# A change to a kernel

A Trainium2 kernel in raw Bass. Each change is traced through the code before it is run; then its result is given, and at the end why.

## The inputs

From the reference program:

~~~python
D_MODEL = 1024
BATCH = 1
SEQ = 512
DEPTH = 1
DEC_BATCH = 8
DEC_SEQ = 4
PAST_LEN = 4096
PAGE_SIZE = 128
W_POOL = D_MODEL // 2
POOL_WINDOWS = (2, 4, 8, 16)
N_POOL_GROUPS = len(POOL_WINDOWS)
POOL_GC = W_POOL // N_POOL_GROUPS
POOL_HIST = max(POOL_WINDOWS) - 1
W_SGU = D_MODEL // 2
SGU_HEADS = 4
SGU_HC = W_SGU // SGU_HEADS
CHUNK = 128
W_CONV = D_MODEL // 2
CONV_WIDTH = 31
CONV_HIST = CONV_WIDTH - 1
N_BRANCH = 3
IN_COLS = W_POOL + 2 * W_SGU + 2 * W_CONV + N_BRANCH * D_MODEL
N_GROUPS = 4
EXPERTS_PER_GROUP = 8
N_EXPERTS = N_GROUPS * EXPERTS_PER_GROUP
TOP_K_INNER = 2
D_EXPERT = D_MODEL // 2
MOE_BLOCK = 128
EPS = 1e-6
kernel_name = 'hybrid_pool_sgu_conv_hmoe_step'
_drawn_inputs = setup_inputs
def setup_inputs(seed: int = 0) -> dict:
    key = jax.random.key(seed)
    ks = jax.random.split(key, 32)
    f32 = jnp.float32
    def nrm(k, shape, scale):
        return jax.random.normal(k, shape, f32) * scale
    L = DEPTH
    return {
        'x_prompt': nrm(ks[0], (BATCH, SEQ, D_MODEL), 1.0),
        'x_sample': nrm(ks[1], (DEC_BATCH, DEC_SEQ, D_MODEL), 1.0),
        'state_pool': nrm(ks[2], (L, DEC_BATCH, POOL_HIST, W_POOL), 1.0),
        'state_conv': nrm(ks[3], (L, DEC_BATCH, CONV_HIST, W_CONV), 0.5),
        'mix_norm_g': 1.0 + nrm(ks[4], (L, D_MODEL), 0.05),
        'w_in': nrm(ks[5], (L, D_MODEL, IN_COLS), D_MODEL ** -0.5),
        'pool_w': nrm(ks[6], (L, N_POOL_GROUPS, POOL_GC, POOL_GC), POOL_GC ** -0.5),
        'pool_scale': 1.0 + nrm(ks[7], (L, W_POOL), 0.1),
        'sgu_norm_g': 1.0 + nrm(ks[8], (L, W_SGU), 0.05),
        'sgu_norm_b': nrm(ks[9], (L, W_SGU), 0.02),
        'sgu_w': nrm(ks[10], (L, SGU_HEADS, CHUNK, CHUNK), CHUNK ** -0.5),
        'sgu_b': 1.0 + nrm(ks[11], (L, SGU_HEADS, CHUNK), 0.1),
        'conv_w': nrm(ks[12], (L, CONV_WIDTH, W_CONV), CONV_WIDTH ** -0.5),
        'conv_b': nrm(ks[13], (L, W_CONV), 0.02),
        'conv_norm_g': 1.0 + nrm(ks[14], (L, W_CONV), 0.05),
        'conv_norm_b': nrm(ks[15], (L, W_CONV), 0.02),
        'w_branch_pool': nrm(ks[16], (L, W_POOL, D_MODEL), W_POOL ** -0.5),
        'w_branch_sgu': nrm(ks[17], (L, W_SGU, D_MODEL), W_SGU ** -0.5),
        'w_branch_conv': nrm(ks[18], (L, W_CONV, D_MODEL), W_CONV ** -0.5),
        'w_out': nrm(ks[19], (L, D_MODEL, D_MODEL), D_MODEL ** -0.5),
        'ffn_norm_g': 1.0 + nrm(ks[20], (L, D_MODEL), 0.05),
        'w_group': nrm(ks[21], (L, D_MODEL, N_GROUPS), D_MODEL ** -0.5),
        'b_group': nrm(ks[22], (L, N_GROUPS), 0.01),
        'w_router': nrm(ks[23], (L, D_MODEL, N_EXPERTS), D_MODEL ** -0.5),
        'b_router': nrm(ks[24], (L, N_EXPERTS), 0.01),
        'w_gate_e': nrm(ks[25], (L, N_EXPERTS, D_MODEL, D_EXPERT), D_MODEL ** -0.5),
        'w_up_e': nrm(ks[26], (L, N_EXPERTS, D_MODEL, D_EXPERT), D_MODEL ** -0.5),
        'w_down_e': nrm(ks[27], (L, N_EXPERTS, D_EXPERT, D_MODEL), D_EXPERT ** -0.5),
        'final_norm_g': 1.0 + nrm(ks[28], (D_MODEL,), 0.05),
    }
def setup_inputs(seed=0):
    import zlib
    import numpy as np
    out = dict(_drawn_inputs(seed))
    spreads = {}
    factors = {'b_router': 4.28}
    for name, (base, spread) in spreads.items():
        noise = np.random.default_rng([zlib.crc32(name.encode()), seed]).standard_normal(out[name].shape)
        drawn = base * np.exp(spread * noise) if base else spread * noise
        out[name] = __import__('jax').numpy.asarray(drawn.astype(out[name].dtype))
    for name, factor in factors.items():
        out[name] = (out[name] * factor).astype(out[name].dtype)
    return out
~~~

## The kernel

This version passes the check below. Parts that the changes do not touch are left out, as marked.

~~~python
from contextlib import ExitStack
import concourse.bass as bass
import concourse.mybir as mybir
import numpy as np
from concourse.alu_op_type import AluOpType as ALU
F32 = mybir.dt.float32
F32R = mybir.dt.float32r
I32 = mybir.dt.int32
ACT = mybir.ActivationFunctionType
AX = mybir.AxisListType.X
P = 128
D = 1024
KD = D // P
W = 512
KW = W // P
SEQ = 512
NSEQ, STEP = 8, 4
NS = NSEQ * STEP
T = SEQ + NS
HT = T // 2
NCH = SEQ // P + 1
PH, CH = 15, 30
TAPS = 31
WINDOWS = (2, 4, 8, 16)
NG, EPG, NE = 4, 8, 32
DE = 512
CAP = 64
MAXB = T // CAP
NOVF = (2 * T - 1) // CAP
NBLK = NE + NOVF
EPS = 1e-6
OFF = 8192.0
PEXT = PH + SEQ + NSEQ * (PH + STEP)
CEXT = CH + SEQ + NSEQ * (CH + STEP)
IN_COLS = W * 5 + 3 * D
def chunk_rows(c):
    return P if c < NCH - 1 else NS
def _columns(parts):
    at, out = 0, {}
    for name, n in parts:
        out[name] = slice(at, at + n)
        at += n
    return out, at
CONST, NCONST = _columns([
# ... lines 45 to 73 left out
def build(nc, d, out):
    ctx = ExitStack()
    with ctx:
        program(nc, d, out, ctx)
def program(nc, d, out, ctx):
    def sb(name, shape, dt=F32):
        return ctx.enter_context(nc.sbuf_tensor(name, shape, dt))
    def next_place():
        return (nc.sbuf_base + 31) // 32 * 32
    def over(name, shape, dt, tensor_at, first=0):
        return nc.alloc_sbuf_tensor_at(name, shape, dt, offset=tensor_at + 4 * first)
    def sem(name):
        return ctx.enter_context(nc.semaphore(name))
# ... lines 87 to 101 left out
    row_a = sb("row_a", [P, T])
    router = sb("router", [P, KD, NG + NE])
    router_b = sb("router_b", [P, NG + NE])
    stat = sb("stat", [P, 112])
# ... lines 106 to 109 left out
    ps = ctx.enter_context(nc.psum_tensor("ps", [P, 8, 512], F32))
# ... lines 111 to 124 left out
    SPARE = (3 * KW * T + 4736) // 2
# ... lines 126 to 137 left out
    xT = xx[:, 0:KD * T].rearrange("p (k t) -> p k t", t=T)
# ... lines 139 to 151 left out
    at = [0]
    def scratch(*shape):
        n = int(np.prod(shape))
        v = mid[:, at[0]:at[0] + n]
        at[0] += n
        assert at[0] <= 4736
        if len(shape) == 2:
            v = v.rearrange("p (a b) -> p a b", b=shape[1])
        return v
# ... lines 161 to 168 left out
    ident = const["ident"]
    MG, PSC, CB, CG, CNB, TAP, FG = 0, 8, 12, 16, 20, 24, 24 + 4 * TAPS
    xn2_dram = nc.dram_tensor("xn2_rows", (T, D), F32, kind="Internal").ap()
    y_dram = nc.dram_tensor("expert_rows", (T * 2 * 2, W), F32, kind="Internal").ap()
    def slot(r):
        return ps[:, 2 * r:2 * r + 2, 0:HT]
    def slot_flat(r, n=T):
        return ps[:, 2 * r:2 * r + 2, :].rearrange("p b n -> p (b n)")[:, 0:n]
    def halves(v):
        return v.rearrange("p (b n) -> p b n", b=2)
    def y_place(c):
        if c < 4:
            return gu0[:].rearrange("p m k f -> p (m k f)")[:, c * 2 * D:(c + 1) * 2 * D]
        return slot1[:, 0:2 * D]
    def halves_at(t, q):
        return t[:, bass.ds(q, 1)].rearrange("p a (b n) -> p (a b) n", b=2)
    logits = scratch(NCH, NG + NE)
# ... lines 186 to 207 left out
    both = scratch(5, 2 * NCH)
# ... lines 209 to 221 left out
    product = sem("product")
    act_took = sem("act_took")
    dve_took = sem("dve_took")
# ... lines 225 to 288 left out
    N_SETUP = KD + 4
    A_SETUP, D_SETUP = KD + 3, KD + 1
    N_PROJ, A_PROJ = N_SETUP + 16, A_SETUP + 16
    N_V, A_V = N_PROJ + NCH, A_PROJ + NCH
    N_G0, A_G0 = N_V + 4, A_V + 4
    N_S, A_S, D_S = N_G0 + 11, A_G0 + 2 + KW, D_SETUP + 5 + KW
    NJ = D // (2 * P)
    N_D1, A_D1, D_D1 = N_S + 8 * (NJ - 1), A_S + 4 * (NJ - 1), D_S + 4 * (NJ - 1)
    N_D2, D_D2 = N_D1 + 6, D_D1 + 6
    N_B, A_B, D_B = N_D2 + 16, A_D1 + 8, D_D2 + 8
    N_O, D_O = N_B + 2 * NCH, D_B + 2 * NCH
    N_T, A_T, D_T = N_O + KD, A_B + KD // 2, D_O + KD // 2
    N_L = N_T + 2
    w_in = d["w_in"][0]
    proj_cols = [3 * W, 3 * W + 256, 4 * W, 4 * W + 256, 0, 256, W, W + 256, 2 * W, 2 * W + 256]
    def gate_pair(b, j):
        return w_in[:, 5 * W + b * D + j * 256:][:, 0:256]
    def branch_pair(b, j):
        return d[("w_branch_pool", "w_branch_sgu", "w_branch_conv")[b]][0][:, j * 256:(j + 1) * 256]
    pairs = [w_in[:, c:c + 256] for c in proj_cols] + [gate_pair(b, 0) for b in range(2)]
    for j in range(NJ):
        pairs += [branch_pair(b, j) for b in range(2)]
        if j + 1 < NJ:
            pairs += [gate_pair(b, j + 1) for b in range(2)]
    for i in range(NJ // 2):
        pairs += [gate_pair(2, 2 * i + c) for c in range(2)] + [branch_pair(2, 2 * i + c) for c in range(2)]
    pairs += [d["w_out"][0][:, j * 256:(j + 1) * 256] for j in range(4)]
    FIRST_G0, FIRST_D1, FIRST_D2 = 10, 12, 12 + 4 * NJ - 2
    FIRST_OUT = len(pairs) - 4
    LATE_TAPS = 3
    EARLY_TAPS = TAPS - LATE_TAPS * (NJ - 1)
    FINAL_ORDER = (0, 1, 2, 3, 4)
    def expert_gu(m, e):
        w = d["w_gate_e" if m == 0 else "w_up_e"][0]
        return w[bass.ds(e, 1)].rearrange("e (h p c) f -> p (e h) (c f)", h=2, c=4)
    def expert_dn(e):
        return d["w_down_e"][0][bass.ds(e, 1)].rearrange("e (h p c) n -> p (e h) (c n)", h=2, c=2)
    @block.sync
    def _(sp):
        for c in range(NCH):
            src = d["x_prompt"][0][c * P:(c + 1) * P] if c < NCH - 1 else d["x_sample"].rearrange("b i n -> (b i) n")
            sp.dma_start(x[0:chunk_rows(c), c], src).then_inc(x_loaded[c], 16)
        sp.dma_start(cst[:], d["shape_constants"]).then_inc(const_loaded, 16)
        sp.dma_start(param_rows[0:124, 0], d["conv_w"][0].rearrange("k (q c) -> (k q) c", c=P)).then_inc(param_loaded, 16)
        for first, name in ((MG, "mix_norm_g"), (PSC, "pool_scale"), (CB, "conv_b"), (CG, "conv_norm_g"),
                            (CNB, "conv_norm_b"), (24, "ffn_norm_g")):
            rows = d[name][0].rearrange("(k c) -> k c", c=P)
            sp.dma_start(param_rows[first:first + rows.shape[0], 1], rows).then_inc(param_loaded, 16)
        for n in range(2):
            sp.dma_start(wring[n], pairs[n].rearrange("(k p) n -> p k n", p=P)).then_inc(wring_loaded[n], 16)
        for a in range(2):
            sp.dma_start(conv_rows[0:120, a], d["state_conv"][0][4 * a:4 * a + 4].rearrange("b i c -> (b i) c")).then_inc(rows_loaded, 16)
        sp.dma_start(pool_rows[0:120], d["state_pool"][0].rearrange("b i c -> (b i) c")).then_inc(rows_loaded, 16)
        sp.dma_start(sgu_w_rows, d["sgu_w"][0].rearrange("h t s -> t h s")).then_inc(rows_loaded, 16)
        sp.wait_ge(zeroed, 1)
        for b in range(NSEQ):
            for h in range(KW):
                sp.dma_start(step_w[b * STEP:(b + 1) * STEP, h, b * STEP:(b + 1) * STEP],
                             d["sgu_w"][0][h, 0:STEP, 0:STEP].rearrange("t s -> s t")).then_inc(step_loaded, 16)
        late = [
# ... lines 349 to 351 left out
            (bias_rows[:], d["sgu_b"][0].partition_broadcast(P)),
            (router[:, :, 0:NG], d["w_group"][0].rearrange("(k p) n -> p k n", p=P)),
            (router[:, :, NG:], d["w_router"][0].rearrange("(k p) n -> p k n", p=P)),
            (router_b[:, 0:NG], d["b_group"][0].partition_broadcast(P)),
            (router_b[:, NG:], d["b_router"][0].partition_broadcast(P)),
        ]
        for dst, src in late:
# ... lines 359 to 361 left out
        for n in range(2, len(pairs)):
            if n == FIRST_D1 + 2:
# ... lines 364 to 368 left out
                for b in range(NSEQ):
                    r = slice(b * STEP, (b + 1) * STEP)
                    sp.dma_start(out["pool_sample"][0][b, PH - STEP:PH], states[r, 1]).then_inc(states_stored, 16)
                    sp.dma_start(out["conv_sample"][0][b, CH - STEP:CH], states[r, 3]).then_inc(states_stored, 16)
# ... lines 373 to 377 left out
            sp.wait_ge(low_ready, n - 1)
            rows = pairs[n].rearrange("(k p) n -> p k n", p=P)
            sp.dma_start(wring[n % 2][:, 0:rows.shape[1]], rows).then_inc(wring_loaded[n % 2], 16)
        def load_gate_up(e, s, m):
            rows = gu[s][:, m].rearrange("p (h c) f -> p h (c f)", h=2)
            sp.dma_start(rows, expert_gu(m, e)).then_inc(gu_loaded[s], 16)
        def load_down(e, s):
            sp.dma_start(dn[s].rearrange("p (h c) n -> p h (c n)", h=2), expert_dn(e)).then_inc(dn_loaded[s], 16)
# ... lines 386 to 403 left out
        def load_expert(e, s, after):
            sp.wait_ge(gu_done, after)
            for m in range(2):
                load_gate_up(e, s, m)
            sp.wait_ge(dn_done, after)
            load_down(e, s)
# ... lines 410 to 427 left out
        for c in (4, 0, 1, 2, 3):
            n = chunk_rows(c)
            sp.dma_start(y_place(c)[0:n], y_rows[c * P:c * P + n]).then_inc(y_loaded[c], 16)
        for i, c in enumerate(FINAL_ORDER):
            sp.wait_ge(final_done, i + 1)
            n = chunk_rows(c)
            dst = out["y_prompt"][0][c * P:(c + 1) * P] if c < NCH - 1 else out["y_sample"].rearrange("b i n -> (b i) n")
            sp.dma_start(dst, x[0:n, c]).then_inc(outs_stored, 16)
        sp.wait_ge(outs_stored, 16 * (1 + NCH))
        sp.wait_ge(states_stored, 16 * (4 + 2 * NSEQ))
    @block.tensor
    def _(pe):
        pe.wait_ge(const_loaded, 16)
        pe.wait_ge(param_loaded, 16 * 7)
        pe.transpose(ps[:, 6, 0:124], param_rows[0:124, 0], ident[0:124, 0:124])
        pe.transpose(ps[:, 6, 124:124 + 32], param_rows[0:32, 1], ident[0:32, 0:32]).then_inc(product, 1)
        pe.wait_ge(x_normed, NCH)
        for k in range(KD):
# ... lines 446 to 449 left out
            for c in range(NCH):
                n = chunk_rows(c)
                last = pe.transpose(ps[:, 2 * (k % 4) + c // 4, (c % 4) * P:(c % 4) * P + n],
                                    x[0:n, c, k * P:(k + 1) * P], ident[0:n, 0:n])
            last.then_inc(product, 1)
        pe.wait_ge(rows_loaded, 16 * 4)
# ... lines 456 to 468 left out
        def column_tiles(s, rhs, kt, r, c):
            high, low = rhs
            for k in range(kt):
                for w, parts in ((w_high[s], (high, low)), (w_low[s], (high,))):
                    for half in range(2):
                        for part in parts:
                            last = pe.matmul(ps[:, 2 * r + half, 0:HT], w[:, k, c * P:(c + 1) * P],
                                             part[:, k, half * HT:(half + 1) * HT],
                                             start=(k == 0 and len(parts) == 2 and part is high),
                                             stop=(k == kt - 1 and len(parts) == 1))
            return last
# ... lines 480 to 490 left out
        def token_chunks(lhs, w, s):
            for c in range(NCH):
                n = chunk_rows(c)
                for k in range(KD):
                    last = pe.matmul(ps[0:n, c, s * 256:(s + 1) * 256], lhs[:, k, c * P:c * P + n], w[:, k],
                                     start=(k == 0), stop=(k == KD - 1))
                if s == 1:
                    last.then_inc(product, 1)
            if s == 0:
                last.then_inc(half_rows, 1)
        def token_chunks(lhs, s, tiles_ready=None):
            high, low = lhs
            for c in range(NCH):
                n = chunk_rows(c)
                for k in range(KD):
                    if c == 0 and k >= KD - 2 and tiles_ready is not None:
                        pe.wait_ge(tiles_ready, k + 1)
                    for part, w in ((high, w_high[s]), (high, w_low[s]), (low, w_high[s])):
                        last = pe.matmul(ps[0:n, c, s * 256:(s + 1) * 256], part[:, k, c * P:c * P + n], w[:, k],
                                         start=(k == 0 and part is high and w is w_high[s]),
                                         stop=(k == KD - 1 and part is low))
                if s == 1:
                    last.then_inc(product, 1)
            if s == 0:
                last.then_inc(half_rows, 1)
# ... lines 516 to 519 left out
        for g in range(4):
# ... lines 521 to 524 left out
            column_tiles(g // 2, xs, KD, (g + 3) % 4, g % 2).then_inc(product, 1)
        for n, (rows, prompt, sample) in enumerate([
            (PH, lambda q: proj[:, 8 + q, SEQ - PH:SEQ], lambda q: proj[:, 8 + q, SEQ:T]),
            (CH, lambda q: cext[:, q, SEQ:SEQ + CH], lambda q: proj[:, q, SEQ:T]),
        ]):
# ... lines 530 to 533 left out
            for q in range(KW):
                pe.transpose(ps[0:rows, bank, q * P:(q + 1) * P], prompt(q), ident)
                last = pe.transpose(ps[0:NS, bank + 1, q * P:(q + 1) * P], sample(q), ident)
            last.then_inc(product, 1)
        pe.wait_ge(act_took, A_G0)
# ... lines 539 to 554 left out
        for g in range(KW):
            r = (g + 2) % 4
            pe.wait_ge(dve_took, D_SETUP + g + 2)
            for half in range(2):
                last = pe.matmul(ps[:, 2 * r + half, 0:HT], pool_w[:, g], pool_d[:, g, half * HT:(half + 1) * HT],
                                 start=True, stop=True)
            last.then_inc(product, 1)
        def branches(i, first_slot):
            for b in range(4):
# ... lines 564 to 569 left out
                elif b < 3:
                    pe.wait_ge(act_took, A_D1 - 2 + b)
                else:
                    pe.wait_ge(dve_took, D_D1 + 1)
                column_tiles(b // 2, (y_high[b // 2], y_low[b // 2]), KW, (first_slot + b) % 4, b % 2).then_inc(product, 1)
        def channel_sum(r, src):
            for half in range(2):
                for q in range(KW):
                    last = pe.matmul(ps[:, 2 * r + half, 0:HT], const["ones"], src[:, q, half * HT:(half + 1) * HT],
                                     start=(q == 0), stop=(q == KW - 1))
            last.then_inc(product, 1)
# ... lines 581 to 589 left out
        pe.wait_ge(act_took, A_D1 - 3)
        channel_sum(0, yc)
        branches(NJ - 1, 1)
        pe.wait_ge(squared, KW)
        pe.wait_ge(dve_took, D_D1 + 2)
        channel_sum(1, squares)
        with pe.Fori(0, NJ // 2) as i:
            for g in range(4):
                if g % 2 == 0:
                    pe.wait_ge(low_ready, i * 4 + (FIRST_D2 + g // 2 + 1))
                pe.wait_ge(dve_took, i * 4 + (D_D2 - 3 + g))
                column_tiles(g // 2, xs, KD, (g + 2) % 4, g % 2).then_inc(product, 1)
            pe.wait_ge(conv_low, KW)
            for b in range(4):
                if b % 2 == 0:
                    pe.wait_ge(low_ready, i * 4 + (FIRST_D2 + 2 + b // 2 + 1))
                pe.wait_ge(act_took, i * 4 + (A_D1 + b + 1))
                column_tiles(b // 2, (y_high[2], y_low[2]), KW, (b + 2) % 4, b % 2).then_inc(product, 1)
        pe.wait_ge(merged_low, KD - 2)
        with pe.Fori(0, 2) as i:
            for s in range(2):
                pe.wait_ge(low_ready, i * 2 + (FIRST_OUT + s + 1))
                if s == 0:
                    pe.wait_ge(dve_took, i * NCH + D_B)
                token_chunks((m_high, m_low), s, merged_low)
        def logit_part(k):
            pe.wait_ge(*((act_took, A_B + k // 2 + 1) if k % 2 == 0 else (dve_took, D_O + k // 2 + 1)))
            for half in range(2):
                last = pe.matmul(ps[0:NG + NE, 6 + half, 0:HT], router[:, k], xT[:, k, half * HT:(half + 1) * HT],
                                 start=(k == 0), stop=(k == KD - 1))
            return last
        for k in range(KD):
            pe.wait_ge(dve_took, D_B + NCH + min(2 * k + 2, NCH) if k < 3 else D_O)
            if k >= 3:
                pe.wait_ge(*((act_took, A_B + (k - 3) // 2 + 1) if k % 2 == 1 else (dve_took, D_O + (k - 3 + 1) // 2)))
            for c in range(NCH):
                n = chunk_rows(c)
                last = pe.transpose(ps[:, 2 * (k % 3) + c // 4, (c % 4) * P:(c % 4) * P + n],
                                    x[0:n, c, k * P:(k + 1) * P], ident[0:n, 0:n])
            last.then_inc(product, 1)
            if k >= 1:
                logit_part(k - 1)
        logit_part(KD - 1).then_inc(product, 1)
        pe.wait_ge(dve_took, D_T + 1)
        for c in range(NCH):
            n = chunk_rows(c)
            last = pe.transpose(ps[0:n, 0, c * (NG + NE):(c + 1) * (NG + NE)], row_a[0:NG + NE, c * P:c * P + n],
                                ident[0:NG + NE, 0:NG + NE])
        last.then_inc(product, 1)
        pe.wait_ge(chosen, 1)
        pe.matmul(ps[:, 2, 0:NCH * NE], const["before"], chosen_mask.rearrange("p c e -> p (c e)"), start=True, stop=True)
        pe.matmul(ps[:, 3, 0:NCH * NE], const["ones"], chosen_mask.rearrange("p c e -> p (c e)"),
                  start=True, stop=True).then_inc(product, 1)
        pe.wait_ge(tables_in, 1)
        for c in range(2 * NCH):
            last = pe.matmul(ps[:, 4, 0:2 * NBLK], at_place[:, c], in_block[:, c], start=(c == 0), stop=(c == 2 * NCH - 1))
        last.then_inc(product, 1)
        def turn_rows(e, s, turn, free):
            pe.wait_ge(xg_loaded[s], turn * 16 + 16)
            if free is not None:
                pe.wait_ge(xgT_ready, free)
            v = xg[s].rearrange("p (m c) -> p m c", c=4)
            for c in range(4):
                last = pe.transpose(ps[:, s, c * P:(c + 1) * P], v[:, :, c], ident)
            last.then_inc(xg_turned, 1)
        def gate_up(e, s, w, loads, free):
            pe.wait_ge(xgT_ready, e + 1)
            pe.wait_ge(gu_loaded[w], loads * 32)
            if free is not None:
                pe.wait_ge(hid_ready, free)
            for k in range(KD):
                for g in range(2):
                    last = pe.matmul(ps[g * CAP:(g + 1) * CAP, 2 + s].rearrange("p (m f) -> p m f", m=2),
                                     xgT[s][:, k % 4, (k // 4) * CAP:(k // 4 + 1) * CAP],
                                     gu[w][:, :, k, g * 256:(g + 1) * 256], start=(k == 0), stop=(k == KD - 1))
            last.then_inc(gu_done, 1)
        def turn_hidden(e, s, turn, free):
            pe.wait_ge(hid_ready, e + 1)
            if free is not None:
                pe.wait_ge(hT_ready, free)
            v = hid[s].rearrange("p (m c) -> p m c", c=2)
            for c in range(2):
                last = pe.transpose(ps[:, 4 + s, c * P:(c + 1) * P], v[:, :, c], ident)
            last.then_inc(hid_turned, 1)
        def down(e, s, w, loads, free):
            pe.wait_ge(hT_ready, e + 1)
            pe.wait_ge(dn_loaded[w], loads * 16)
            if free is not None:
                pe.wait_ge(yo_ready, free)
            for k in range(4):
                for g in range(2):
                    last = pe.matmul(ps[g * CAP:(g + 1) * CAP, 6 + s], hT[s][:, k % 2, (k // 2) * CAP:(k // 2 + 1) * CAP],
                                     dn[w][:, k, g * W:(g + 1) * W], start=(k == 0), stop=(k == 3))
            last.then_inc(dn_done, 1)
        pe.wait_ge(routed, 1)
        turn_rows(0, 0, 0, None)
        turn_rows(1, 1, 0, None)
        gate_up(0, 0, 0, 1, None)
        for e in range(2):
            gate_up(e + 1, 1 - e, e + 1, 1, 1 if e else None)
            turn_hidden(e, e, 0, None)
            down(e, e, e, 1, None)
            turn_rows(e + 2, e, 1, e + 1)
        turn_hidden(2, 0, 1, 1)
        down(2, 0, 2, 1, 1)
        with pe.Fori(0, NE // 2 - 2) as i:
            for w in range(2):
                e = 2 * i + 3 + w
                gate_up(e, 1 - w, w, i + 2, e - 1)
                turn_rows(e + 1, w, i + 2, e)
                turn_hidden(e, 1 - w, i + 1 + w, e - 1)
                down(e, 1 - w, w, i + 2, e - 1)
        e = NE - 1
        gate_up(e, 1, 0, NE // 2, e - 1)
        turn_hidden(e, 1, e // 2, e - 1)
        down(e, 1, 0, NE // 2, e - 1)
        n_over = pe.value_load(ovf[0:1, NOVF:NOVF + 1], min_val=0, max_val=NOVF)
        with pe.Fori(0, NOVF) as j:
            with pe.If(n_over > j):
                turn_rows(NE + j, 0, NE // 2 + j, NE + j)
                gate_up(NE + j, 0, 0, NE // 2 + 1 + j, NE + j)
                turn_hidden(NE + j, 0, NE // 2 + j, NE + j)
                down(NE + j, 0, 0, NE // 2 + 1 + j, NE + j)
    @block.scalar
    def _(act):
        n_own = [0]
        def own(instruction):
            n_own[0] += 1
            instruction.then_inc(act_step, 1)
            act.wait_ge(act_step, n_own[0])
        def high_part(s, turn, kt=KD):
            act.wait_ge(wring_loaded[s], turn * 16 + 16)
            nc.scalar.copy(w_high[s][:, 0:kt], wring[s][:, 0:kt]).then_inc(high_ready, 1)
        act.wait_ge(zeroed, 2)
        for c in range(NCH):
            n = chunk_rows(c)
            act.wait_ge(x_loaded[c], 16)
            own(nc.scalar.activation(junk[0:n], x[0:n, c], ACT.Square, accum_out=stat[0:n, c:c + 1]))
        nc.scalar.copy(stat[:, 10:10 + NCH], stat[:, 0:NCH]).then_inc(mean_sq, 1)
        act.wait_ge(root_in, 1)
        nc.scalar.activation(stat[:, 5:5 + NCH], stat[:, 0:NCH], ACT.Sqrt).then_inc(root, 1)
        act.wait_ge(product, 1)
        nc.scalar.copy(param[:, TAP:TAP + 4 * TAPS], ps[:, 6, 0:124])
        nc.scalar.copy(param[:, FG:FG + KD], ps[:, 6, 148:156])
        nc.scalar.copy(param[:, 0:24], ps[:, 6, 124:148]).then_inc(act_took, 1)
        act.wait_ge(act_took, 1)
        for k in range(KD):
# ... lines 737 to 739 left out
        for q in range(KW):
            last = nc.scalar.copy(
                cext[:, q, CH + SEQ:].rearrange("p (b i) -> p b i", i=CH + STEP)[:, :, 0:CH],
                ps[:, 4 + q // 2, (q % 2) * 240:(q % 2) * 240 + 240].rearrange("p (b i) -> p b i", i=CH))
        last.then_inc(act_took, 1)
        act.wait_ge(product, KD + 3)
        nc.scalar.copy(pool_hist.rearrange("p q t -> p (q t)"), ps[:, 6, 0:480]).then_inc(act_took, 1)
        high_part(1, 0)
        def take_projections(lo, hi):
            with act.Fori(lo, hi) as i:
                for r in range(4):
                    act.wait_ge(product, i * 4 + (N_SETUP + r + 1))
                    nc.scalar.copy(halves_at(proj, i * 4 + r), slot(r)).then_inc(act_took, 1)
                    if r % 2 == 1:
                        high_part(r // 2, i + 1)
# ... lines 755 to 761 left out
        for c in range(NCH):
            n = chunk_rows(c)
            act.wait_ge(product, N_PROJ + c + 1)
            nc.scalar.copy(vn[0:n, c], ps[0:n, c]).then_inc(act_took, 1)
        high_part(1, 5)
        def take_gate(g, r):
            return nc.scalar.activation(halves(gates[:, g]), slot(r), ACT.Sigmoid).then_inc(act_took, 1)
        for g in range(4):
            act.wait_ge(product, N_V + g + 1)
# ... lines 771 to 773 left out
            if g == 0:
                act.wait_ge(root_in, 2)
                nc.scalar.activation(stat[:, 20:20 + NCH], stat[:, 15:15 + NCH], ACT.Sqrt).then_inc(root, 1)
        for n, rows in enumerate((PH, CH)):
            act.wait_ge(product, N_G0 + n + 1)
            bank = (6, 0)[n]
            nc.scalar.copy(states[0:rows, 2 * n], ps[0:rows, bank])
            nc.scalar.copy(states[0:NS, 2 * n + 1], ps[0:NS, bank + 1]).then_inc(act_took, 1)
        for g in range(KW):
            act.wait_ge(product, N_G0 + 7 + g + 1)
            nc.scalar.activation(halves(y_high[0][:, g]), slot((g + 2) % 4), ACT.Identity,
                                 scale=param[:, PSC + g:PSC + g + 1]).then_inc(act_took, 1)
        act.wait_ge(sgu_done, 2 * KW)
        for h in range(KW):
            nc.scalar.copy(y_high[1][:, h], yb[:, h]).then_inc(sgu_high, 1)
        with act.Fori(0, NJ - 1) as i:
            for b in range(2):
# ... lines 791 to 798 left out
        for q in range(KW):
            act.wait_ge(*((centred, q + 1) if q < KW - 1 else (dve_took, D_D1 + 1)))
            nc.scalar.activation(squares[:, q], yc[:, q], ACT.Square).then_inc(squared, 1)
        for b in range(2):
            act.wait_ge(product, N_D1 + 1 + 2 * b + 2)
            high_part(b, FIRST_D2 // 2)
        act.wait_ge(dve_took, D_D2)
        nc.scalar.activation(row_a[:], row_a[:], ACT.Sqrt).then_inc(root, 1)
        for q in range(KW):
            act.wait_ge(swish_in, q + 1)
# ... lines 809 to 812 left out
        for q in range(KW):
            act.wait_ge(yc_done, q + 1)
            nc.scalar.copy(y_high[2][:, q], yc[:, q]).then_inc(conv_high, 1)
        with act.Fori(0, NJ // 2) as i:
            for g in range(4):
# ... lines 818 to 821 left out
                    high_part(g // 2, i * 2 + (FIRST_D2 // 2 + 1), KW)
            for b in range(4):
                if b % 2 == 1:
                    act.wait_ge(product, i * 8 + (N_D2 + 4 + b + 1))
                    high_part(b // 2, i * 2 + (FIRST_D2 // 2 + 2))
                act.wait_ge(merged_done, i * 4 + b + 1)
                nc.scalar.copy(m_high[:, bass.ds(i * 4 + b, 1)].rearrange("p a t -> p (a t)"),
                               merged[:, bass.ds(i * 4 + b, 1)].rearrange("p a t -> p (a t)")).then_inc(merged_high, 1)
        act.wait_ge(half_rows, 2)
        high_part(0, FIRST_OUT // 2 + 1)
        act.wait_ge(product, N_B + NCH)
        high_part(1, FIRST_OUT // 2 + 1)
        for i in range(2):
            for c in range(NCH):
                n = chunk_rows(c)
                act.wait_ge(dve_took, D_B + i * NCH + c + 1)
                if i == 1 and c == NCH - 1:
                    act.wait_ge(product, N_O + 1)
                    nc.scalar.copy(xT[:, 0], slot_flat(0)).then_inc(act_took, 1)
                own(nc.scalar.activation(junk_h[0:n], x[0:n, c, i * W:(i + 1) * W], ACT.Square,
                                         accum_out=stat[0:n, 30 + i * NCH + c:][:, 0:1]))
        nc.scalar.copy(stat[:, 40:50], stat[:, 30:40]).then_inc(mean_sq, 1)
        for k in range(2, KD, 2):
            act.wait_ge(product, N_O + k + 1)
            nc.scalar.copy(xT[:, k], slot_flat(k % 3)).then_inc(act_took, 1)
        act.wait_ge(root_in, 3)
        nc.scalar.activation(stat[:, 55:60], stat[:, 50:55], ACT.Sqrt).then_inc(root, 1)
        act.wait_ge(rstd_in, 1)
        for c in range(NCH):
            n = chunk_rows(c)
            nc.scalar.activation(xn2[0:n, c], x[0:n, c], ACT.Identity, scale=stat[0:n, 60 + c:61 + c]).then_inc(h_scaled, 1)
        act.wait_ge(exp_in, 1)
        nc.scalar.activation(group_exp, group_exp, ACT.Exp).then_inc(exp_done, 1)
        act.wait_ge(exp_in, 2)
        nc.scalar.activation(pair_exp, pair_exp, ACT.Exp).then_inc(exp_done, 1)
        def silu(e, s, turn, free):
            act.wait_ge(gu_done, e + 1)
            if free is not None:
                act.wait_ge(hid_ready, free)
            nc.scalar.activation(sig[s], ps[:, 2 + s, 0:256], ACT.Silu).then_inc(sig_ready, 1)
        def take_hidden(e, s, turn, free):
            act.wait_ge(hid_turned, e + 1)
            if free is not None:
                act.wait_ge(dn_done, free)
            nc.scalar.copy(hT[s].rearrange("p c m -> p (c m)"), ps[:, 4 + s, 0:256]).then_inc(hT_ready, 1)
        def take_output(e, s, turn, free):
            act.wait_ge(dn_done, e + 1)
            if free is not None:
                act.wait_ge(scattered[s], turn * 16)
            nc.scalar.copy(yo[s], ps[:, 6 + s]).then_inc(yo_ready, 1)
        for e in range(2):
            for stage in (silu, take_hidden, take_output):
                stage(e, e, 0, None)
        with act.Fori(1, NE // 2) as i:
            for s in range(2):
# ... lines 877 to 884 left out
        for c in FINAL_ORDER:
            n = chunk_rows(c)
            act.wait_ge(*((summed, c + 1) if c < NCH - 1 else (pool_summed, 1)))
            own(nc.scalar.activation(flat_y[0:n, 0:D], x[0:n, c], ACT.Square, accum_out=stat[0:n, 60 + c:61 + c]))
            nc.scalar.activation(stat[0:n, 65 + c:66 + c], stat[0:n, 60 + c:61 + c], ACT.Sqrt,
                                 scale=1.0 / D, bias=stat[0:n, 95:96]).then_inc(final_root, 1)
    @block.vector
    def _(dve):
        v = nc.vector
        n_own = [0]
        def own(instruction):
            n_own[0] += 1
            instruction.then_inc(dve_step, 1)
            dve.wait_ge(dve_step, n_own[0])
        def wide(a, shape):
            return a.broadcast_to(shape)
        dve.wait_ge(mean_sq, 1)
        v.tensor_scalar(stat[:, 0:NCH], stat[:, 10:10 + NCH], 1.0 / D, EPS, ALU.mult, ALU.add).then_inc(root_in, 1)
        dve.wait_ge(root, 1)
        own(v.reciprocal(stat[:, 10:10 + NCH], stat[:, 5:5 + NCH]))
        for c in range(NCH):
            n = chunk_rows(c)
            v.tensor_scalar(x[0:n, c], x[0:n, c], stat[0:n, 10 + c:11 + c], None, ALU.mult).then_inc(x_normed, 1)
        for k in range(KD):
            dve.wait_ge(act_took, 1 + k + 1)
# ... lines 910 to 917 left out
        for k in range(KD):
            v.tensor_scalar(router[:, k], router[:, k], param[:, FG + k:FG + k + 1], None, ALU.mult)
        dve.wait_ge(zeroed, 3)
        for q in range(KW):
# ... lines 922 to 927 left out
        def tap(k, n_before):
            for q in range(KW):
                w = param[:, bass.ds(k * KW + (TAP + q), 1)]
                for part, (src, acc) in enumerate((
                    (cext[:, q, bass.ds(k, SEQ)], yc[:, q, 0:SEQ]),
                    (cext[:, q, CH + SEQ:].rearrange("p (b i) -> p b i", i=CH + STEP)[:, :, bass.ds(k, STEP)],
                     yc[:, q, SEQ:T].rearrange("p (b i) -> p b i", i=STEP)),
                )):
                    if n_before is None:
                        last = v.tensor_scalar(acc, src, w, param[:, CB + q:CB + q + 1], ALU.mult, ALU.add)
                    else:
                        dve.wait_ge(tap_step, n_before * (2 * KW) + (1 - 2 * KW + 2 * q + part))
                        last = v.scalar_tensor_tensor(acc, src, w, acc, ALU.mult, ALU.add)
                    last.then_inc(tap_step, 1)
        for k in range(EARLY_TAPS):
            tap(k, k if k else None)
        mv = stat[:, 96:106].rearrange("p (c m) -> p c m", m=2)
        bn6 = stat[:, 106:112]
        for c in range(NCH):
            n = chunk_rows(c)
            dve.wait_ge(act_took, A_PROJ + c + 1)
            own(v.bn_stats(bn6[0:n], vn[0:n, c]))
            own(v.bn_aggr(mv[0:n, c], bn6[0:n]))
        v.tensor_scalar(stat[:, 15:15 + NCH], mv[:, :, 1], EPS, None, ALU.add).then_inc(root_in, 1)
        dve.wait_ge(late_loaded, 16 * 8)
        dve.wait_ge(root, 2)
        own(v.reciprocal(stat[:, 25:25 + NCH], stat[:, 20:20 + NCH]))
        for c in range(NCH):
            n = chunk_rows(c)
            own(v.tensor_scalar(vn[0:n, c], vn[0:n, c], mv[0:n, c, 0:1], stat[0:n, 25 + c:26 + c], ALU.subtract, ALU.mult))
            own(v.tensor_tensor(vn[0:n, c], vn[0:n, c], sgu_rows[0:n, 0], ALU.mult))
            v.tensor_tensor(vn[0:n, c], vn[0:n, c], sgu_rows[0:n, 1], ALU.add).then_inc(v_normed, 1)
# ... lines 960 to 975 left out
        for g in range(KW):
            dve.wait_ge(act_took, A_S - KW + g + 1)
            v.scalar_tensor_tensor(halves(y_low[0][:, g]), slot((g + 2) % 4), param[:, PSC + g:PSC + g + 1],
                                   halves(y_high[0][:, g].bitcast(F32)), ALU.mult, ALU.subtract).then_inc(dve_took, 1)
        def merge(i, first_slot, taken):
            dve.wait_ge(act_took, i * 4 + A_S)
            for b in range(4):
                m = halves_at(merged, i * 2 + b % 2)
                t = halves(tmp[b % 2][:, 0:T])
                dve.wait_ge(product, i * 8 + (N_S + b + 1) if first_slot == 0 else N_D1 + 1 + b + 1)
                v.tensor_tensor(m if b < 2 else t, slot((first_slot + b) % 4), halves(gates[:, b]), ALU.mult).then_inc(dve_took, 1)
                if b >= 2:
                    dve.wait_ge(dve_took, i * 4 + (taken + b + 1))
                    v.tensor_tensor(m, m, t, ALU.add).then_inc(merged_part, 1)
            dve.wait_ge(merged_part, i * 2 + 2)
# ... lines 991 to 995 left out
        dve.wait_ge(tap_step, 2 * KW * TAPS)
        v.memset(stat[:, 95:96], EPS).then_inc(conv_done, 1)
        dve.wait_ge(product, N_D1 + 1)
        for q in range(KW):
            v.scalar_tensor_tensor(halves(yc[:, q]), slot(0), -1.0 / W, halves(yc[:, q]), ALU.mult, ALU.add).then_inc(
                centred if q < KW - 1 else dve_took, 1)
        merge(NJ - 1, 1, D_S + 1)
        dve.wait_ge(product, N_D2)
        v.tensor_scalar(halves(row_a[:]), slot(1), 1.0 / W, EPS, ALU.mult, ALU.add).then_inc(dve_took, 1)
        dve.wait_ge(root, 3)
        own(v.reciprocal(row_a[:], row_a[:]))
        for q in range(KW):
            own(v.tensor_tensor(yc[:, q], yc[:, q], row_a[:], ALU.mult))
            v.tensor_scalar(yc[:, q], yc[:, q], param[:, CG + q:CG + q + 1], param[:, CNB + q:CNB + q + 1],
                            ALU.mult, ALU.add).then_inc(swish_in, 1)
# ... lines 1011 to 1017 left out
        with dve.Fori(0, NJ // 2) as i:
            for b in range(4):
                m = halves_at(merged, i * 4 + b)
                t = halves(tmp[b % 2][:, 0:T])
                dve.wait_ge(act_took, i * 4 + (A_D1 + b + 1))
                dve.wait_ge(product, i * 8 + (N_D2 + 4 + b + 1))
                v.tensor_tensor(t, slot((b + 2) % 4), halves(gates[:, b]), ALU.mult).then_inc(dve_took, 1)
                dve.wait_ge(dve_took, i * 4 + (D_D2 + b + 1))
                v.tensor_tensor(m, m, t, ALU.add).then_inc(merged_done, 1)
                dve.wait_ge(merged_high, i * 4 + b + 1)
                v.tensor_tensor(halves_at(m_low, i * 4 + b), m, halves_at(m_high, i * 4 + b).bitcast(F32),
                                ALU.subtract).then_inc(merged_low, 1)
        dve.wait_ge(merged_done, KD)
        dve.wait_ge(x_again, 32)
        for i in range(2):
            for c in range(NCH):
                n = chunk_rows(c)
                dve.wait_ge(product, N_B + i * NCH + c + 1)
                v.tensor_tensor(x[0:n, c, i * W:(i + 1) * W], ps[0:n, c], x[0:n, c, i * W:(i + 1) * W],
                                ALU.add).then_inc(dve_took, 1)
        for k in range(1, KD, 2):
            dve.wait_ge(product, N_O + k + 1)
            v.tensor_copy(xT[:, k], slot_flat(k % 3)).then_inc(dve_took, 1)
            if k == 1:
                dve.wait_ge(mean_sq, 2)
                own(v.tensor_tensor(stat[:, 50:55], stat[:, 40:45], stat[:, 45:50], ALU.add))
                v.tensor_scalar(stat[:, 50:55], stat[:, 50:55], 1.0 / D, EPS, ALU.mult, ALU.add).then_inc(root_in, 1)
        dve.wait_ge(root, 4)
        v.reciprocal(stat[:, 60:65], stat[:, 55:60]).then_inc(rstd_in, 1)
        dve.wait_ge(rstd_in, 1)
        own(v.memset(logits, 0.0))
        dve.wait_ge(product, N_T + 1)
        v.tensor_copy(halves(row_a[0:NG + NE]), ps[0:NG + NE, 6:8, 0:HT]).then_inc(dve_took, 1)
        dve.wait_ge(product, N_T + 2)
        lg = ps[:, 0, 0:NCH * (NG + NE)].rearrange("p (c e) -> p c e", c=NCH)
        for c in range(NCH):
            n = chunk_rows(c)
            last = v.scalar_tensor_tensor(logits[0:n, c], lg[0:n, c], stat[0:n, 60 + c:61 + c], router_b[0:n], ALU.mult, ALU.add)
        own(last)
        def s5(i):
            return small[:, i]
        def w5(i, n):
            return wide(small[:, i].unsqueeze(2), [P, NCH, n])
        def c5(name, n):
            return wide(const[name].unsqueeze(1), [P, NCH, n])
        gl, el = logits[:, :, 0:NG], logits[:, :, NG:]
        own(v.tensor_reduce(s5(1), gl, AX, ALU.max))
        v.tensor_tensor(group_exp, gl, w5(1, NG), ALU.subtract).then_inc(exp_in, 1)
        own(v.tensor_tensor(cand[:, :, 0:NG], gl, w5(1, NG), ALU.not_equal))
        own(v.scalar_tensor_tensor(cand[:, :, 0:NG], cand[:, :, 0:NG], 64.0, c5("group", NG), ALU.mult, ALU.add))
        own(v.tensor_reduce(s5(2), cand[:, :, 0:NG], AX, ALU.min))
        own(v.tensor_tensor(cand, c5("group_of", NE), w5(2, NE), ALU.is_equal))
        own(v.tensor_tensor(masked, el, cand, ALU.mult))
        own(v.tensor_scalar(cand, cand, -1.0, 1e30, ALU.add, ALU.mult))
        own(v.tensor_tensor(masked, masked, cand, ALU.add))
        for k in range(2):
            own(v.tensor_reduce(s5(3 + k), masked, AX, ALU.max))
            own(v.tensor_tensor(cand, masked, w5(3 + k, NE), ALU.not_equal))
            own(v.scalar_tensor_tensor(cand, cand, 64.0, c5("expert", NE), ALU.mult, ALU.add))
            own(v.tensor_reduce(s5(5 + k), cand, AX, ALU.min))
            own(v.tensor_tensor(one_hot[k], c5("expert", NE), w5(5 + k, NE), ALU.is_equal))
            if k == 0:
                own(v.scalar_tensor_tensor(masked, one_hot[0], -1e31, masked, ALU.mult, ALU.add))
        v.tensor_tensor(pair_exp, s5(4), s5(3), ALU.subtract).then_inc(exp_in, 1)
        own(v.tensor_tensor(chosen_mask, one_hot[0], one_hot[1], ALU.add))
# ... lines 1083 to 1099 left out
        def b10(i, n):
            return wide(both[:, i].unsqueeze(2), [P, 2 * NCH, n])
        def c10(name, n):
            return wide(const[name].unsqueeze(1), [P, 2 * NCH, n])
# ... lines 1104 to 1110 left out
        own(v.tensor_reduce(both[:, 2], by_step, AX, ALU.add))
        own(v.scalar_tensor_tensor(both[:, 3], both[:, 2], -float(CAP), both[:, 0], ALU.mult, ALU.add))
        own(v.tensor_tensor(at_place, c10("place", P), b10(3, P), ALU.is_equal))
        own(v.tensor_tensor(both[:, 4], both[:, 1], both[:, 2], ALU.add))
# ... lines 1115 to 1126 left out
        dve.wait_ge(product, N_L + 2)
        rows = ps[:, 4, 0:2 * NBLK]
        own(v.tensor_scalar(empty, rows, 0.0, OFF, ALU.is_equal, ALU.mult))
        own(v.scalar_tensor_tensor(empty, empty, const["half"], rows, ALU.add, ALU.add))
        v.tensor_scalar(block_rows[:], empty, -2.0, None, ALU.add).then_inc(routed, 1)
        def take_rows(e, s, turn, free):
            dve.wait_ge(xg_turned, e + 1)
            if free is not None:
                dve.wait_ge(gu_done, free)
            v.tensor_copy(xgT[s].rearrange("p c m -> p (c m)"), ps[:, s]).then_inc(xgT_ready, 1)
        def times_up(e, s, turn, free):
            dve.wait_ge(sig_ready, e + 1)
            if free is not None:
                dve.wait_ge(hid_turned, free)
            v.tensor_tensor(hid[s], sig[s], ps[:, 2 + s, 256:512], ALU.mult).then_inc(hid_ready, 1)
        dve.wait_ge(xn2_stored, 16 * NCH)
        take_rows(0, 0, 0, None)
        for e in range(2):
            take_rows(e + 1, 1 - e, e, None if e == 0 else 1)
            times_up(e, e, 0, None)
        with dve.Fori(1, NE // 2 - 1) as i:
# ... lines 1148 to 1155 left out
        with dve.Fori(0, NOVF) as j:
            with dve.If(n_over > j):
                take_rows(NE + j, 0, NE // 2 + j, NE + j)
                times_up(NE + j, 0, NE // 2 + j, NE + j)
        own(v.memset(stat[:, 95:96], EPS))
        dve.wait_ge(norm_rows_loaded, 32)
        def last_sum(c):
            dve.wait_ge(y_loaded[c], 16)
            yr = y_place(c).rearrange("p (k n) -> p k n", k=2)
            own(v.scalar_tensor_tensor(x[:, c], yr[:, 0], gate_of[:, 0, c:c + 1], x[:, c], ALU.mult, ALU.add))
            v.scalar_tensor_tensor(x[:, c], yr[:, 1], gate_of[:, 1, c:c + 1], x[:, c], ALU.mult, ALU.add).then_inc(summed, 1)
        def last_norm(c):
            n = chunk_rows(c)
            dve.wait_ge(final_root, FINAL_ORDER.index(c) + 1)
            own(v.reciprocal(stat[0:n, 70 + c:71 + c], stat[0:n, 65 + c:66 + c]))
            v.scalar_tensor_tensor(x[0:n, c], x[0:n, c], stat[0:n, 70 + c:71 + c], final_row[0:n], ALU.mult, ALU.mult).then_inc(final_done, 1)
        last_sum(0)
        last_sum(1)
# ... lines 1174 to 1181 left out
    def _(pool):
        g = nc.gpsimd
        n_own = [0]
        def own(instruction):
            n_own[0] += 1
            instruction.then_inc(pool_step, 1)
            pool.wait_ge(pool_step, n_own[0])
        g.memset(step_w, 0.0).then_inc(zeroed, 1)
        g.memset(stat[:], 1.0).then_inc(zeroed, 1)
        g.memset(cext[:, :, 0:CH], 0.0).then_inc(zeroed, 1)
        def low_part(s, n, kt=KD):
            if not (isinstance(n, int) and n == 0):
                pool.wait_ge(high_ready, n)
            g.tensor_tensor(w_low[s][:, 0:kt], wring[s][:, 0:kt], w_high[s][:, 0:kt].bitcast(F32), ALU.subtract).then_inc(low_ready, 1)
        def window_sums(q):
            pool.wait_ge(act_took, A_SETUP + 8 + q + 1)
            p_q = proj[:, 2 * KW + q]
            own(g.memset(tmp[0][:, 0:PH], 0.0))
            own(g.tensor_copy(tmp[0][:, PH:PH + SEQ], p_q[:, 0:SEQ]))
            ext = tmp[0][:, PH + SEQ:].rearrange("p (b i) -> p b i", i=PH + STEP)
            own(g.tensor_copy(ext[:, :, 0:PH], pool_hist[:, q].rearrange("p (b i) -> p b i", i=PH)))
            own(g.tensor_copy(ext[:, :, PH:], p_q[:, SEQ:T].rearrange("p (b i) -> p b i", i=STEP)))
            for level in range(q + 1):
                src, dst, shift = tmp[level % 2], tmp[(level + 1) % 2], 1 << level
                own(g.tensor_tensor(dst[:, shift:], src[:, shift:], src[:, 0:PEXT - shift], ALU.add))
                own(g.tensor_copy(dst[:, 0:shift], src[:, 0:shift]))
        def less_token(q):
            s = tmp[(q + 1) % 2]
            w = float(WINDOWS[q])
            own(g.tensor_scalar(pool_d[:, q, 0:SEQ], s[:, PH:PH + SEQ], 1 / w, None, ALU.mult))
            own(g.tensor_tensor(pool_d[:, q, 0:16], s[:, PH:PH + 16], const["count"][:, 16 * q:16 * q + 16], ALU.mult))
            own(g.tensor_scalar(pool_d[:, q, SEQ:T].rearrange("p (b i) -> p b i", i=STEP),
                                s[:, PH + SEQ:].rearrange("p (b i) -> p b i", i=PH + STEP)[:, :, PH:], 1 / w, None, ALU.mult))
            g.tensor_tensor(pool_d[:, q], pool_d[:, q], proj[:, 2 * KW + q], ALU.subtract).then_inc(pool_done, 1)
# ... lines 1216 to 1249 left out
        def gather(e, s, turn, free):
            if free is not None:
                pool.wait_ge(xg_turned, free)
                pool.sem_inc(waits_met, 1)
            g.tensor_copy(idx_now[:, s:s + 1], block_rows[:, bass.ds(e, 1)]).then_inc(gather_idx[s], 1)
            pool.wait_ge(gather_idx[s], turn + 1)
            pool.sem_inc(waits_met, 1)
            pool.indirect_dma_start(xg[s], None, xn2_dram.rearrange("t (h n) -> (t h) n", h=2),
                                    bass.IndirectOffsetOnAxis(ap=idx_now[:, s:s + 1], axis=0),
                                    bounds_check=2 * T - 1, oob_is_err=False).then_inc(xg_loaded[s], 16)
        def scatter(e, s, turn, free):
            if free is not None:
                pool.wait_ge(scattered[s], turn * 16)
                pool.sem_inc(waits_met, 1)
            g.tensor_copy(idx_now[:, 2 + s:3 + s], block_rows[:, bass.ds(NBLK + e, 1)]).then_inc(scatter_idx[s], 1)
            pool.wait_ge(scatter_idx[s], turn + 1)
            pool.wait_ge(yo_ready, e + 1)
            pool.sem_inc(waits_met, 1)
            pool.indirect_dma_start(y_dram, bass.IndirectOffsetOnAxis(ap=idx_now[:, 2 + s:3 + s], axis=0), yo[s], None,
                                    bounds_check=4 * T - 1, oob_is_err=False).then_inc(scattered[s], 16)
# ... lines 1270 to 1289 left out
        rows = y_place(NCH - 1)[0:NS].rearrange("p (k n) -> p k n", k=2)
# ... lines 1291 to 1296 left out
INPUTS = [
# ... lines 1298 to 1302 left out
OUTPUTS = [
# ... lines 1304 to 1307 left out
def kernel(**inputs):
    import concourse.bacc as bacc
    from concourse.bass_utils import run_bass_kernel_spmd
    nc = bacc.Bacc("TRN2", target_bir_lowering=False, num_devices=1)
    arrays = {name: np.ascontiguousarray(inputs[name]) for name in INPUTS}
    arrays["shape_constants"] = shape_constants()
    d = {name: nc.dram_tensor("in_" + name, a.shape, F32, kind="ExternalInput").ap() for name, a in arrays.items()}
    out = {name: nc.dram_tensor("out_" + name, shape, F32, kind="ExternalOutput").ap() for name, shape in OUTPUTS}
    build(nc, d, out)
    result = run_bass_kernel_spmd(nc, [{"in_" + name: a for name, a in arrays.items()}], core_ids=[0]).results[0]
    return tuple(result["out_" + name] for name, _ in OUTPUTS)
~~~

## The check

Each version is built for the chip and then run in the instruction-level simulator with its race detector on. The run must end, and the outputs must be finite and agree with the reference within bounds. A version can fail by a data race, a semaphore race, a deadlock, NaN or inf, wrong values, a read of memory that it has not written, or a refusal by the build. The simulator fills memory that was never written with NaN and refuses most reads of bytes that still belong to an earlier tile.

## Change 1, to the kernel above

~~~diff
--- before.py
+++ after.py
@@ -318,6 +318,7 @@
     LATE_TAPS = 3
     EARLY_TAPS = TAPS - LATE_TAPS * (NJ - 1)
     FINAL_ORDER = (0, 1, 2, 3, 4)
+    logit_halves = [(slice(0, NG + NE), slice(0, 2 * P)), (slice(CAP, CAP + NG + NE), slice(2 * P, T))]
     def expert_gu(m, e):
         w = d["w_gate_e" if m == 0 else "w_up_e"][0]
         return w[bass.ds(e, 1)].rearrange("e (h p c) f -> p (e h) (c f)", h=2, c=4)
@@ -614,8 +615,8 @@
                 token_chunks((m_high, m_low), s, merged_low)
         def logit_part(k):
             pe.wait_ge(*((act_took, A_B + k // 2 + 1) if k % 2 == 0 else (dve_took, D_O + k // 2 + 1)))
-            for half in range(2):
-                last = pe.matmul(ps[0:NG + NE, 6 + half, 0:HT], router[:, k], xT[:, k, half * HT:(half + 1) * HT],
+            for half, (rows, tokens) in enumerate(logit_halves):
+                last = pe.matmul(ps[rows, 6 + half, 0:tokens.stop - tokens.start], router[:, k], xT[:, k, tokens],
                                  start=(k == 0), stop=(k == KD - 1))
             return last
         for k in range(KD):
@@ -631,10 +632,12 @@
                 logit_part(k - 1)
         logit_part(KD - 1).then_inc(product, 1)
         pe.wait_ge(dve_took, D_T + 1)
+        pe.wait_ge(act_took, A_T + 1)
         for c in range(NCH):
             n = chunk_rows(c)
-            last = pe.transpose(ps[0:n, 0, c * (NG + NE):(c + 1) * (NG + NE)], row_a[0:NG + NE, c * P:c * P + n],
-                                ident[0:NG + NE, 0:NG + NE])
+            rows = logit_halves[0 if c < 2 else 1][0]
+            last = pe.transpose(ps[0:n, 0, c * (NG + NE):(c + 1) * (NG + NE)], row_a[rows, c * P:c * P + n],
+                                ident[rows, rows])
         last.then_inc(product, 1)
         pe.wait_ge(chosen, 1)
         pe.matmul(ps[:, 2, 0:NCH * NE], const["before"], chosen_mask.rearrange("p c e -> p (c e)"), start=True, stop=True)
@@ -683,8 +686,8 @@
             last.then_inc(dn_done, 1)
         pe.wait_ge(routed, 1)
         turn_rows(0, 0, 0, None)
+        gate_up(0, 0, 0, 1, None)
         turn_rows(1, 1, 0, None)
-        gate_up(0, 0, 0, 1, None)
         for e in range(2):
             gate_up(e + 1, 1 - e, e + 1, 1, 1 if e else None)
             turn_hidden(e, e, 0, None)
@@ -846,6 +849,9 @@
             nc.scalar.copy(xT[:, k], slot_flat(k % 3)).then_inc(act_took, 1)
         act.wait_ge(root_in, 3)
         nc.scalar.activation(stat[:, 55:60], stat[:, 50:55], ACT.Sqrt).then_inc(root, 1)
+        act.wait_ge(product, N_T + 1)
+        rows, tokens = logit_halves[1]
+        nc.scalar.copy(row_a[rows, tokens], ps[rows, 7, 0:T - 2 * P]).then_inc(act_took, 1)
         act.wait_ge(rstd_in, 1)
         for c in range(NCH):
             n = chunk_rows(c)
@@ -1047,7 +1053,8 @@
         dve.wait_ge(rstd_in, 1)
         own(v.memset(logits, 0.0))
         dve.wait_ge(product, N_T + 1)
-        v.tensor_copy(halves(row_a[0:NG + NE]), ps[0:NG + NE, 6:8, 0:HT]).then_inc(dve_took, 1)
+        rows, tokens = logit_halves[0]
+        v.tensor_copy(row_a[rows, tokens], ps[rows, 6, 0:2 * P]).then_inc(dve_took, 1)
         dve.wait_ge(product, N_T + 2)
         lg = ps[:, 0, 0:NCH * (NG + NE)].rearrange("p (c e) -> p c e", c=NCH)
         for c in range(NCH):
~~~

### Trace

1. The diff, hunk by hunk.
- Hunk 1: defines `logit_halves`. Half 0 is rows 0:36, tokens 0:256. Half 1 is rows 64:100, tokens 256:544.
- Hunk 2: the `logit_part` outputs become `ps[0:36, 6, 0:256]` and `ps[64:100, 7, 0:288]`.
- Hunk 3: PE gains `pe.wait_ge(act_took, A_T + 1)`. The logit transposes read `row_a[rows, ...]` and `ident[rows, rows]`.
- Hunk 4: `gate_up(0, ...)` moves before `turn_rows(1, ...)` (banks 2 and 1; `xgT_ready`, `gu_done`, `xg_turned`).
- Hunk 5: ACT waits for `product >= N_T + 1`, copies bank 7 into `row_a[64:100, 256:544]` and increments `act_took`.
- Hunk 6: the DVE copy shrinks to bank 6 and `row_a[0:36, 0:256]`, still incrementing `dve_took`.

2. Shapes. T = 544, so T - 2P = 288, the width of tokens 256:544. 288 fp32 values fit one bank of 512. `router[:, k]` is [128, 36] and matches 36 output partitions. Half 1 starts at PSUM partition 64. The Trainium skill's page "TensorE: Matmul & The Clock Gate" says tile positions lie at 0/32/64/96 and follow the operands' start partitions: the row from the SBUF operands, the column from the output. Column position 64 with 36 columns ends at 100, inside the array. The two groups sit in banks 6 and 7, and each has `start=(k == 0)`, so neither clears the other's written-bits.

3. Token coverage of the transposes. c = 0 reads `row_a[0:36, 0:128]` and c = 1 reads `row_a[0:36, 128:256]`; the DVE copy writes both. c = 2 reads `row_a[64:100, 256:384]`, c = 3 reads 384:512, and c = 4 (n = 32) reads 512:544. The ACT copy writes all three. Both copies keep their partitions from source to destination. `shape_constants` is left out; if `ident` is the identity its name and its use as `ident[0:n, 0:n]` imply, the diagonal block `ident[64:100, 64:100]` is a 36×36 identity. Both operands start at partition 64, a legal position.

4. Does `act_took` reach exactly A_T + 1 at the new copy? After A_B the ACT copies `xT[:, 0]` (A_B + 1) and k = 2, 4, 6 (A_B + 4 = A_T). The new copy gives A_T + 1. The printed later ACT code increments other semaphores only. Earlier waits on `act_took` use values up to A_B + 4, and the copy comes after `product >= N_T + 1`, which PE raises only after passing those waits. The counts agree.

5. Can the new waits form a cycle? `product` reaches N_O + 8 = N_T after eight transposes, and `logit_part(7)` gives N_T + 1. `logit_part(7)` needs `dve_took >= D_O + 4`, the DVE copy of `xT[:, 7]`, which needs `product >= N_O + 8`. ACT before its new wait needs `root_in >= 3`, raised by DVE at k = 1. ACT raises `root` to 4 before the new wait, so DVE's `wait_ge(root, 4)` is met. Nothing ahead of N_T + 1 needs `h_scaled`. No cycle here.

6. Older users of `row_a`. ACT now writes it. DVE's last earlier access is `own(v.tensor_tensor(yc[:, q], yc[:, q], row_a[:], ALU.mult))`, completed before later `dve_took` increments that PE waits on before N_T + 1. ACT's own Sqrt on `row_a` incremented `root`, which DVE awaited as `root, 3`, on the same chain. ACT reads bank 7 while DVE reads bank 6, which are different banks and disjoint parts of `row_a`. The next printed writes to banks 6 and 7 are in `down`, behind `pe.wait_ge(act_took, A_T + 1)` and `pe.wait_ge(dve_took, D_T + 1)`. Ordered.

7. Hunk 4: can `gate_up(0)` before `turn_rows(1)` hang? `gate_up(0, 0, 0, 1, None)` needs `xgT_ready >= 1` and `gu_loaded[0] >= 32`. DVE's `take_rows(0, 0, 0, None)` needs `xn2_stored` and `xg_turned >= 1`, which `turn_rows(0)` gives. `turn_rows(1)` needs `xg_loaded[1] >= 16`; `gather` waits on `xg_turned` only when `free` is set, never on `gu_done`. The calls of `gather` and the first expert loads are left out. `xg_turned` still counts 1 for e = 0 and 2 for e = 1. `gu_done` becomes 1 earlier, still meaning `gate_up(0)` finished. Bank 1 is written by `turn_rows(1)` and read by `take_rows(1)` after `xg_turned >= 2`. Bank 2 is written by `gate_up(0)` and read by `silu` after `gu_done >= 1`. Earlier readers of banks 1 and 2 sit before `routed`, which PE has awaited. The swap leaves each wait with its meaning.

8. The neighbours of the changed transposes on PE. All five write bank 0, columns c·36 to (c+1)·36, on partitions 0:n. Before the change every one took its operands from partition 0. Now c = 0 and 1 take 36 rows from partition 0, and c = 2, 3, 4 take 36 rows from partition 64. By step 2's rule the row tile comes from the operands' start partition, so these are row tiles at 0 and at 64, rows 0–35 and 64–99, which do not overlap.

9. Is anything between c = 1 and c = 2? The loop has no wait, and the only increment is `last.then_inc(product, 1)` after c = 4. c = 1 writes `ps[0:128, 0, 36:72]` and c = 2 writes `ps[0:128, 0, 72:108]`: the same bank, all four quadrants. The TensorE page says matmuls in distinct row groups run concurrently, starting a few nanoseconds apart; program order fixes start and end order, not exclusion. The Trainium skill's page "PSUM — Partial Sum Buffer" says different row tiles may not access one bank at once, that software must synchronise them, and that two such writes into one bank and quadrant raise the collision error from 4 fp32 columns up. These write 36 columns each. Disjoint columns do not help, since a different address in the same bank and quadrant still collides. This is a PSUM bank conflict between two unordered PE writes.

10. Does the printed code mix row tiles in a bank elsewhere? `gate_up` and `down` differ in output partition (`g * CAP`), a column tile, with operands from partition 0. `logit_part` likewise. The mix in step 9 is new with hunk 3.

11. Weighing. Shapes, coverage, semaphore counts and the reordering close in steps 2 to 7. The one fault found is the pair of transposes c = 1 and c = 2, issued back to back into bank 0 on every schedule. A refusal of the partition-64 operands by the build would come earlier, but the positions meet the stated rule. The remaining doubt is whether the race detector flags two PE writes at disjoint columns; if it does not, the values are right. The forecast is a bank conflict.

Verdict before the run: it fails with a data race (chance of passing: 36 in 100).

### Result

The version failed with a data race.

~~~text
PsumBankConflict: PSUM bank conflict (core 0): PE WRITE(ps) and the earlier PE WRITE(ps) both use PSUM bank 0, partitions 0-31, and nothing orders them: the earlier instruction is PE instruction #3392 and engine PE is only synchronized with PE instructions through #3390. PSUM collision: two Tensor Engine matmuls from different row tiles (stationary operands at SBUF partitions 0 and 64, tiling mode 64x128) write the same PSUM bank quadrant (partitions 0-127 and 0-127) without ordering. The PE array runs different row tiles of one tiling mode concurrently; on trn2 this is NRT error 1004 (PSUM_COLLISION) at 4 or more fp32 columns per matmul and silently wrong sums at 1-2 columns.
Prior Instruction I-2299 :  PE Matmult out=[dt.float32@ps_set+36:[[4096, 128], [1, 36]]] in=[dt.float32@cst_set:[[903, 36], [1, 36]], dt.float32@row_a_set+128:[[544, 36], [1, 128]]] start_tensor_calc=True stop_tensor_calc=True is_transpose=True tile_size=(64, 128) tile_position=(0, 0) 
Current Instruction I-2300 :  PE Matmult out=[dt.float32@ps_set+72:[[4096, 128], [1, 36]]] in=[dt.float32@cst_set+57856:[[903, 36], [1, 36]], dt.float32@row_a_set+35072:[[544, 36], [1, 128]]] start_tensor_calc=True stop_tensor_calc=True is_transpose=True tile_size=(64, 128) tile_position=(64, 0) 
~~~

## Trying a fix

Step 9 found this fault: I-2299 is transpose c = 1 (`row_a_set+128`, row 0) and I-2300 is c = 2 (`row_a_set+35072`, row 64), both in bank 0. Bank 1 is free until `turn_rows(1, ...)`, so the second row tile moves there.

~~~diff
--- before.py
+++ after.py
@@ -637,5 +637,5 @@
             n = chunk_rows(c)
             rows = logit_halves[0 if c < 2 else 1][0]
-            last = pe.transpose(ps[0:n, 0, c * (NG + NE):(c + 1) * (NG + NE)], row_a[rows, c * P:c * P + n],
+            last = pe.transpose(ps[0:n, 0 if c < 2 else 1, c * (NG + NE):(c + 1) * (NG + NE)], row_a[rows, c * P:c * P + n],
                                 ident[rows, rows])
         last.then_inc(product, 1)
@@ -1057,8 +1057,8 @@
         v.tensor_copy(row_a[rows, tokens], ps[rows, 6, 0:2 * P]).then_inc(dve_took, 1)
         dve.wait_ge(product, N_T + 2)
-        lg = ps[:, 0, 0:NCH * (NG + NE)].rearrange("p (c e) -> p c e", c=NCH)
+        lg = [ps[:, b, 0:NCH * (NG + NE)].rearrange("p (c e) -> p c e", c=NCH) for b in range(2)]
         for c in range(NCH):
             n = chunk_rows(c)
-            last = v.scalar_tensor_tensor(logits[0:n, c], lg[0:n, c], stat[0:n, 60 + c:61 + c], router_b[0:n], ALU.mult, ALU.add)
+            last = v.scalar_tensor_tensor(logits[0:n, c], lg[0 if c < 2 else 1][0:n, c], stat[0:n, 60 + c:61 + c], router_b[0:n], ALU.mult, ALU.add)
         own(last)
         def s5(i):
~~~

Row tiles 0 and 64 now write banks 0 and 1, and the DVE reads each chunk where it was written. Bank 1's old reader, the `xT[:, 6]` copy, precedes `act_took` A_T + 1; its next writer follows `routed`. Counts stay. The single increment after c = 4 covers both tiles, since matmuls finish in order. A left-out use of `lg`, or a fault hidden until now, is the remaining risk. Chance of passing: 85 in 100.

The patched version passed the check.

The run confirms that one bank per row tile cures the fault, on the simulator only, as the patched version was not run on a chip. The patch adds no wait and keeps every part of the change; it takes bank 1 as a second bank for the logit transposes. No left-out use of `lg` stopped the run. The swap of `gate_up` and `turn_rows` was not tested alone.

## Why change 1 failed

The rule that decides the case comes from the Trainium skill's page "PSUM — Partial Sum Buffer": two writes from different row tiles of one tiling mode into one bank and quadrant collide if they overlap in time, so software must order them or give them separate banks. Before the change all five transposes read `row_a[0:NG + NE, ...]`, one row tile, and needed neither. That page gives the collision error as measured on a chip from 4 fp32 columns per matmul up, and these transposes write 36.

The trace in hindsight. Steps 8 and 9 decided it and hold. The results settle both doubts of step 11: the build accepted the partition-64 operands, and the detector flags two PE writes at disjoint columns. Step 3 rested on the left-out `shape_constants` for `ident[64:100, 64:100]`, step 7 on the left-out `gather` calls and first expert loads, and step 4 on printed ACT code only. The patched version keeps the operands, waits and order those steps judged, so the check accepts them together.

To carry over. When a change moves the SBUF operands of some PE matmuls or transposes to another start partition, list the PSUM bank and quadrants that each writes. Writes from different row tiles of one tiling mode into one bank and quadrant need a completion wait or an explicit drain between them, or separate banks, even where their columns are disjoint.
